# A change to a kernel

A Trainium2 kernel in raw Bass. Each change is traced through the code before it is run; then its result is given, and at the end why.

## The inputs

From the reference program:

~~~python
D_MODEL = 1024
BATCH = 1
SEQ = 4096
DEPTH = 1
CHUNK = 64
N_META = 16
WINDOW = 128
WIN_CHUNKS = WINDOW // CHUNK
HEAD_DIM = 64
N_Q_HEADS = 8
N_KV_HEADS = 2
Q_PER_KV = N_Q_HEADS // N_KV_HEADS
ATTN_WIDTH = N_Q_HEADS * HEAD_DIM
KV_WIDTH = N_KV_HEADS * HEAD_DIM
CONV_WIDTH = D_MODEL // 2
CONV_K = 3
N_BRANCH = 2
N_GROUPS = 4
EXPERTS_PER_GROUP = 8
N_EXPERTS = N_GROUPS * EXPERTS_PER_GROUP
TOP_K = 2
EXPERT_HIDDEN = D_MODEL // 2
LN_EPS = 1e-5
NEG_INF = -1e30
IN_WIDTHS = (ATTN_WIDTH, KV_WIDTH, KV_WIDTH, CONV_WIDTH, CONV_WIDTH, CONV_WIDTH, N_BRANCH * D_MODEL)
IN_COLS = sum(IN_WIDTHS)
IN_SPLITS = tuple(int(c) for c in np.cumsum(IN_WIDTHS)[:-1])
kernel_name = "hybrid_swa_sink_shortconv_hiermoe_deepnorm"
_drawn_inputs = setup_inputs
def setup_inputs(seed: int = 0) -> dict:
    key = jax.random.key(seed)
    ks = jax.random.split(key, 24)
    f32 = jnp.float32
    beta = (8.0 * DEPTH) ** -0.25
    nrm = lambda k, shape, s: jax.random.normal(k, shape, f32) * s
    D = D_MODEL
    col_scale = np.ones((IN_COLS,), np.float32)
    v0 = ATTN_WIDTH + KV_WIDTH
    col_scale[v0:v0 + KV_WIDTH] = beta
    w_in = nrm(ks[2], (DEPTH, D, IN_COLS), D ** -0.5) * jnp.asarray(col_scale)
    return {
        "x": nrm(ks[0], (BATCH, SEQ, D), 1.0),
        "meta_tokens": nrm(ks[1], (N_META, D), 1.0),
        "ln0_g": 1.0 + nrm(ks[3], (D,), 0.02),
        "ln0_b": nrm(ks[4], (D,), 0.02),
        "w_in": w_in,
        "attn_sinks": nrm(ks[5], (DEPTH, N_Q_HEADS), 1.0),
        "conv_w": nrm(ks[6], (DEPTH, CONV_K, CONV_WIDTH), CONV_K ** -0.5),
        "w_attn_out": nrm(ks[7], (DEPTH, ATTN_WIDTH, D), beta * ATTN_WIDTH ** -0.5),
        "w_conv_out": nrm(ks[8], (DEPTH, CONV_WIDTH, D), beta * CONV_WIDTH ** -0.5),
        "w_o": nrm(ks[9], (DEPTH, D, D), beta * D ** -0.5),
        "ln1_g": 1.0 + nrm(ks[10], (DEPTH, D), 0.02),
        "ln1_b": nrm(ks[11], (DEPTH, D), 0.02),
        "w_router_group": nrm(ks[12], (DEPTH, D, N_GROUPS), D ** -0.5),
        "b_router_group": nrm(ks[13], (DEPTH, N_GROUPS), 0.01),
        "w_router_expert": nrm(ks[14], (DEPTH, D, N_EXPERTS), D ** -0.5),
        "b_router_expert": nrm(ks[15], (DEPTH, N_EXPERTS), 0.01),
        "w_exp_gate": nrm(ks[16], (DEPTH, N_EXPERTS, D, EXPERT_HIDDEN), D ** -0.5),
        "w_exp_up": nrm(ks[17], (DEPTH, N_EXPERTS, D, EXPERT_HIDDEN), D ** -0.5),
        "w_exp_down": nrm(ks[18], (DEPTH, N_EXPERTS, EXPERT_HIDDEN, D), beta * EXPERT_HIDDEN ** -0.5),
        "ln2_g": 1.0 + nrm(ks[19], (DEPTH, D), 0.02),
        "ln2_b": nrm(ks[20], (DEPTH, D), 0.02),
    }
def setup_inputs(seed=0):
    import zlib
    import numpy as np
    out = dict(_drawn_inputs(seed))
    spreads = {}
    factors = {'meta_tokens': 64.0,
     'attn_sinks': 33.031,
     'b_router_group': 27.268,
     'b_router_expert': 22.361,
     'ln2_g': 8.065,
     'ln2_b': 8.377,
     'w_attn_out': 4.239}
    for name, (base, spread) in spreads.items():
        noise = np.random.default_rng([zlib.crc32(name.encode()), seed]).standard_normal(out[name].shape)
        drawn = base * np.exp(spread * noise) if base else spread * noise
        out[name] = __import__('jax').numpy.asarray(drawn.astype(out[name].dtype))
    for name, factor in factors.items():
        out[name] = (out[name] * factor).astype(out[name].dtype)
    return out
~~~

## The kernel

This version passes the check below. Parts that the changes do not touch are left out, as marked.

~~~python
import concourse.bass as bass
from concourse import mybir
from contextlib import ExitStack
import math
FP32 = mybir.dt.float32
F32R = mybir.dt.float32r
I32 = mybir.dt.int32
ALU = mybir.AluOpType
ACT = mybir.ActivationFunctionType
AX = mybir.AxisListType.X
P = 128
ALPHA = 2.0 ** 0.25
LN_EPS = 1e-5
# ... lines 14 to 19 left out
TOK = 512
TILES = TOK // P
def hold(eng, sem, value):
    eng.wait_ge(sem, value)
    eng.nop(nofuse=True)
def layernorm_stats(v, rows, x, stats, moments, ln_step, step0, ln_moments):
    half = x.shape[1] // 2
    v.bn_stats(stats[0:rows, 0, :], x[:, 0:half])
    v.bn_stats(stats[0:rows, 1, :], x[:, half:2 * half]).then_inc(ln_step, 1)
    hold(v, ln_step, step0 + 1)
    v.bn_aggr(moments[0:rows, :], stats[0:rows, :, :]).then_inc(ln_moments, 1)
# ... lines 31 to 34 left out
def mixer(nc, t, x, w_in, w_attn_out, w_conv_out, w_o, h1):
    D = x.shape[1]
    S = x.shape[0]
    KD = D // P
    BLOCKS = S // TOK
    AW = w_attn_out.shape[0]
    CW = w_conv_out.shape[0]
    KA, KC = AW // P, CW // P
    KVW = 128
    META = t["meta"].shape[0]
    PREV = META + CHUNK
    KEYS = PREV + P
# ... lines 47 to 55 left out
    strips = [("k", 0), ("v", 0)] + [("q", i) for i in range(PAIRS)]
# ... lines 57 to 62 left out
    N = len(strips)
    RAW = 5
# ... lines 65 to 76 left out
    NOUT = len(outputs)
# ... lines 78 to 96 left out
    with ExitStack() as ctx:
        def sb(name, shape, dt=FP32):
            return ctx.enter_context(nc.sbuf_tensor(name, shape, dt))
        def sem(name):
            return ctx.enter_context(nc.semaphore(name))
        raw = sb("raw", [P, RAW, D])
        w_hi = sb("w_hi", [P, 2, D], F32R)
        w_lo = sb("w_lo", [P, 2, D], F32R)
# ... lines 105 to 123 left out
        ident = sb("ident", [P, P])
        g0, b0 = sb("ln0_gain", [P, D]), sb("ln0_bias", [P, D])
        g1, b1 = sb("ln1_gain", [P, D]), sb("ln1_bias", [P, D])
        stats = sb("stats", [P, 2, 6])
        moments = sb("moments", [P, 2])
        rstd = sb("rstd", [P, 1])
        minus_half = sb("minus_half", [P, 1])
        top = sb("top", [P, 4])
# ... lines 132 to 155 left out
        banks = [ctx.enter_context(nc.psum_tensor(f"bank{i}", [P, TOK], FP32)) for i in range(8)]
        pj = banks[0:2]
        quad = banks[2:6]
        tp = banks[6:8]
        with ExitStack() as c1, nc.Block() as block:
            def sem1(name):
                return c1.enter_context(nc.semaphore(name))
# ... lines 163 to 166 left out
                sem1("ln_step"), sem1("ln_moments"), sem1("ln_rstd"), sem1("ln_normed"),
                sem1("ln_scaled"), sem1("ln_done"))
# ... lines 169 to 277 left out
            def _(pe):
# ... lines 279 to 294 left out
                for n, (kind, i) in enumerate(meta_strips):
# ... lines 296 to 302 left out
                    mm.then_inc(pj_ready, 1)
                    pe.wait_ge(pj_ready, n + 1)
                    pe.nop().then_inc(raw_used, 1)
        raw_in = [sem(f"raw_in{i}") for i in range(RAW)]
        x_in = [sem(f"x_in{i}") for i in range(TILES)]
        h1_out = [sem(f"h1_out{i}") for i in range(TILES)]
# ... lines 309 to 315 stand in the diff
        v_ready, v_taken = sem("v_ready"), sem("v_taken")
# ... lines 317 to 323 left out
        wo_ready, wo_taken = sem("wo_ready"), sem("wo_taken")
        hx_ready, hx_hi, hx_lo = sem("hx_ready"), sem("hx_hi"), sem("hx_lo")
        ln_step, ln_moments, ln_rstd, ln_normed, ln_scaled, ln_done = (
            sem("ln_step2"), sem("ln_moments2"), sem("ln_rstd2"), sem("ln_normed2"), sem("ln_scaled2"),
            sem("ln_done2"))
# ... lines 329 to 339 left out
        with nc.Block() as block:
# ... lines 341 to 382 left out
            def _(a):
                def split_hi(b, s):
                    a.wait_ge(raw_in[s % RAW], raw_uses(s, b))
                    a.wait_ge(strip_done, b * N + s + 1)
                    a.activation(w_hi[:, s % 2, :], raw[:, s % RAW, :], ACT.Copy).then_inc(hi_ready, 1)
                def take(b, s):
                    kind, i = strips[s]
                    n = out_no[(s, 0)]
# ... lines 391 to 397 stand in the diff
                        a.activation(vT[:, CHUNK:], got, ACT.Copy).then_inc(taken_act, 1)
                    elif kind == "q":
                        a.activation(qT[:, i, :], got, ACT.Copy).then_inc(taken_act, 1)
                    elif kind == "cc":
                        a.activation(work[0][:, 0:TOK], got, ACT.Copy).then_inc(taken_act, 1)
                    elif kind in ("ga", "gc"):
# ... lines 404 to 457 left out
            def _(v):
# ... lines 459 to 470 left out
                with v.Fori(0, BLOCKS) as b:
# ... lines 472 to 476 left out
                    def split_lo(s):
                        v.wait_ge(hi_ready, b * N + s + 1)
                        v.tensor_tensor(w_lo[:, s % 2, :], raw[:, s % RAW, :], w_hi[:, s % 2, :].bitcast(FP32),
# ... lines 480 to 486 stand in the diff
                        v.wait_ge(pj_taken[n % 2], b * (NOUT // 2) + n // 2 + 2)
                    v.tensor_copy(kT[:, 0:CHUNK], kT[:, TOK:TOK + CHUNK])
                    v.tensor_copy(vT[:, 0:CHUNK], vT[:, TOK:TOK + CHUNK]).then_inc(carried, 1)
                    split_lo(0)
                    for s, (kind, i) in enumerate(strips):
# ... lines 492 to 578 left out
                        if s in HX_AT:
                            q = HX_AT[s]
                            v.wait_ge(hx_hi, b * 2 * TILES + q + 1)
                            dst = (slice(None), slice(4 * (q % 2), 4 * (q % 2) + 4),
                                   slice((q // 2) * P, (q // 2 + 1) * P))
                            v.tensor_tensor(hT_lo[dst], tp[q % 2][:, :].rearrange("p (k c) -> p k c", k=4),
                                            hT_hi[dst].bitcast(FP32), ALU.subtract).then_inc(hx_lo, 1)
                        if kind == "wo" and i % 4 == 3:
                            half = i // 4
# ... lines 588 to 594 stand in the diff
                    assert steps[0] == DVE_STEPS
                v.wait_ge(wo_taken, BLOCKS * 2 * TILES + 1)
# ... lines 597 to 599 left out
            def _(pe):
                def product(out, hi, lo, x_hi, x_lo, first, last):
                    pe.matmul(out, hi, x_hi, start=first, stop=False)
                    pe.matmul(out, hi, x_lo, start=False, stop=False)
                    return pe.matmul(out, lo, x_hi, start=False, stop=last)
                with pe.Fori(0, BLOCKS) as b:
                    pe.wait_ge(hx_lo, b * 2 * TILES + 1)
                    for s, (kind, i) in enumerate(strips):
# ... lines 608 to 665 left out
                        if kind == "wo":
# ... lines 667 to 669 left out
                            for tt in range(TILES):
                                if half == 1 and kk == 0:
                                    pe.wait_ge(wo_taken, b * 2 * TILES + tt + 2)
                                toks = slice(tt * P, (tt + 1) * P)
                                for k in range(2):
                                    w = slice(k * TOK, (k + 1) * TOK)
# ... lines 676 to 688 stand in the diff
                            else:
                                parts = [(hT_hi, hT_lo, 0, KD)]
                            for part, (x_hi, x_lo, k0, ks) in enumerate(parts):
                                no = out_no[(s, part)]
                                pe.wait_ge(pj_taken[no % 2], b * (NOUT // 2) + no // 2 + 1)
                                for k in range(ks):
# ... lines 695 to 703 stand in the diff
                            if n == 1:
                                pe.wait_ge(v_taken, b * 2 + 2)
# ... lines 706 to 722 left out
def route(nc, t, h1, keep):
    S, D = h1.shape[0] - TOK, h1.shape[1]
    KD = D // P
    NT = S // P
    G, E = t["w_rg"].shape[1], t["w_re"].shape[1]
    EG = E // G
    L = G + E
    slot1, slot2, weight1, weight2, slot_token, bounds, slot_tiles = keep
    MT = slot_tiles
    RING = 4
    assert NT % RING == 0
    with ExitStack() as ctx:
        def sb(name, shape, dt=FP32):
            return ctx.enter_context(nc.sbuf_tensor(name, shape, dt))
        def sem(name):
            return ctx.enter_context(nc.semaphore(name))
# ... lines 739 to 742 left out
        ident = sb("r_ident", [P, P])
        before = sb("r_before", [P, P])
# ... lines 745 to 753 left out
        hot1, hot2, both = sb("r_hot1", [P, NT, E]), sb("r_hot2", [P, NT, E]), sb("r_both", [P, NT, E])
        best1, best2, tied = sb("r_best1", [P, NT]), sb("r_best2", [P, NT]), sb("r_tied", [P, NT])
        gap, gap_exp = sb("r_gap", [P, NT]), sb("r_gap_exp", [P, NT])
        earlier = sb("r_earlier", [P, NT, E])
        total = sb("r_total", [P, E])
        tiles_i, tiles_f = sb("r_tiles_i", [P, E], I32), sb("r_tiles_f", [P, E])
        upto, first = sb("r_upto", [P, E]), sb("r_first", [P, E])
# ... lines 761 to 763 left out
        OH = 4
        hot_lo, hot_hi = sb("r_hot_lo", [P, OH, P]), sb("r_hot_hi", [P, OH, MT])
        tp = [ctx.enter_context(nc.psum_tensor(f"r_tp{i}", [P, TOK], FP32)) for i in range(2)]
        lg = [ctx.enter_context(nc.psum_tensor(f"r_lg{i}", [P, L], FP32)) for i in range(2)]
        ranks = [ctx.enter_context(nc.psum_tensor(f"r_rank{i}", [P, TOK], FP32)) for i in range(2)]
        totals = [ctx.enter_context(nc.psum_tensor(f"r_totals{i}", [P, TOK], FP32)) for i in range(2)]
# ... lines 770 to 781 left out
        with nc.Block() as block:
# ... lines 783 to 831 left out
            def _(v):
# ... lines 833 to 893 left out
                link(v.tensor_tensor(total[:, :], earlier[:, NT - 1, :], tot(NT - 1), ALU.add))
                link(v.tensor_scalar(tiles_i[:, :], total[:, :], float(P - 1), None, ALU.add))
# ... lines 896 to 898 left out
                link(v.tensor_tensor_scan(upto[:, :], ones[:, 0:E], tiles_f[:, :], 0.0, ALU.mult, ALU.add))
# ... lines 900 to 906 stand in the diff
                    part = slice(q * half, (q + 1) * half)
                    link(v.tensor_tensor(earlier[:, part, :], earlier[:, part, :],
                                         ranks[q][:, :].rearrange("p (t e) -> p t e", e=E), ALU.add))
                link(v.tensor_tensor(earlier[:, :, :], earlier[:, :, :],
                                     first[:, :].unsqueeze(1).to_broadcast([P, NT, E]), ALU.add))
# ... lines 912 to 931 left out
            def _(pe):
# ... lines 933 to 957 left out
                for j in range(2 * NT):
# ... lines 959 to 962 left out
                    if j < 2 * NT - 1:
                        mm.then_inc(hots_used, 1)
                mm.then_inc(listed_up, 1)
def experts(nc, t, h1, ys, keep):
    D = h1.shape[1]
# ... lines 968 to 979 stand in the diff
            return ctx.enter_context(nc.sbuf_tensor(name, shape, dt))
        def sem(name):
            return ctx.enter_context(nc.semaphore(name))
        raw = sb("e_raw", [P, CH, D])
# ... lines 984 to 1004 stand in the diff
        y_ready = sem("e_y_ready")
        y_act, y_dve = sem("e_y_act"), sem("e_y_dve")
# ... lines 1007 to 1021 stand in the diff
                        sp.dma_start(ys[bass.ds(g * P, P), :], y[:, :]).then_inc(y_out, 16)
# ... lines 1023 to 1030 stand in the diff
                hold(sp, y_out, total * 16 + 16)
            @block.gpsimd
            def _(po):
                po.memset(filler[:, :], 0.0)
                po.memset(ident[:, :], 0.0).then_inc(ident_ready, 1)
                po.wait_ge(ident_ready, 1)
# ... lines 1037 to 1046 stand in the diff
                    po.indirect_dma_start(out=rows[:, :], out_offset=None, in_=h1[:, :],
# ... lines 1048 to 1053 stand in the diff
                def evacuate(count):
                    for half in range(2):
# ... lines 1056 to 1079 stand in the diff
            def _(v):
                def evacuate(hi_count):
                    for half in range(2):
                        v.wait_ge(t_hi, hi_count + half + 1)
# ... lines 1084 to 1113 stand in the diff
                        v.wait_ge(y_out, g * 16 + 16)
                        v.tensor_copy(y[:, TOK:2 * TOK], yp[1][:, :]).then_inc(y_dve, 1)
            @block.tensor
            def _(pe):
                def product(out, hi, lo, x_hi, x_lo, first, last):
                    pe.matmul(out, hi, x_hi, start=first, stop=False)
                    pe.matmul(out, hi, x_lo, start=False, stop=False)
                    return pe.matmul(out, lo, x_hi, start=False, stop=last)
                def transposes(rows_count):
                    pe.wait_ge(rows_in, rows_count)
                    for half in range(2):
                        for k in range(4):
                            c = (4 * half + k) * P
                            mm = pe.transpose(tp[half][:, k * P:(k + 1) * P], rows[:, c:c + P], ident[:, :])
                        mm.then_inc(t_ready, 1)
# ... lines 1129 to 1160 stand in the diff
    slot1, slot2, weight1, weight2, slot_token, bounds, MT = keep
    RING = 4
    with ExitStack() as ctx:
        def sb(name, shape, dt=FP32):
            return ctx.enter_context(nc.sbuf_tensor(name, shape, dt))
        def sem(name):
            return ctx.enter_context(nc.semaphore(name))
        y1, y2 = sb("c_y1", [P, RING, D]), sb("c_y2", [P, RING, D])
        h = sb("c_h", [P, RING, D])
        gain, shift = sb("c_gain", [P, D]), sb("c_bias", [P, D])
        stats, moments, rstd = sb("c_stats", [P, 2, 6]), sb("c_moments", [P, 2]), sb("c_rstd", [P, 1])
        minus_half = sb("c_minus_half", [P, 1])
        index = sb("c_index", [P, RING, 2], I32)
        consts_in = sem("c_consts_in")
        h_in = [sem(f"c_h_in{i}") for i in range(RING)]
        y_in = [sem(f"c_y_in{i}") for i in range(RING)]
        stored = [sem(f"c_stored{i}") for i in range(RING)]
        index_set, summed = sem("c_index_set"), sem("c_summed")
        scaled_h, sum1 = sem("c_scaled_h"), sem("c_sum1")
        ln_step, ln_moments, ln_rstd, ln_normed, ln_scaled, ln_done = (
            sem("c_ln_step"), sem("c_ln_moments"), sem("c_ln_rstd"), sem("c_ln_normed"), sem("c_ln_scaled"),
            sem("c_ln_done"))
        half_set = sem("c_half_set")
        with nc.Block() as block:
            @block.sync
            def _(sp):
                sp.dma_start(gain[:, :], t["ln2_g"].unsqueeze(0).to_broadcast([P, D])).then_inc(consts_in, 16)
                sp.dma_start(shift[:, :], t["ln2_b"].unsqueeze(0).to_broadcast([P, D])).then_inc(consts_in, 16)
                with sp.Fori(0, NT // RING) as i:
                    for u in range(RING):
                        hold(sp, stored[u], i * 16 + 16)
                        sp.dma_start(h[:, u, :], h1[bass.ds(i * RING * P + TOK + u * P, P), :]).then_inc(h_in[u], 16)
            @block.scalar
            def _(a):
                with a.Fori(0, NT // RING) as i:
                    for u in range(RING):
                        a.wait_ge(h_in[u], i * 16 + 16)
                        a.activation(h[:, u, :], h[:, u, :], ACT.Copy, scale=ALPHA).then_inc(scaled_h, 1)
                        if u:
                            a.wait_ge(ln_done, i * RING + u)
                            a.dma_start(out[bass.ds(i * RING * P + (u - 1) * P, P), :], h[:, u - 1, :])\
                             .then_inc(stored[u - 1], 16)
                    a.wait_ge(ln_done, i * RING + RING)
                    a.dma_start(out[bass.ds(i * RING * P + (RING - 1) * P, P), :], h[:, RING - 1, :])\
                     .then_inc(stored[RING - 1], 16)
                for u in range(RING):
                    a.wait_ge(stored[u], (NT // RING + 1) * 16)
            @block.gpsimd
            def _(po):
                def gather(i, u, n):
                    hold(po, summed, n + 1)
                    for q, slot in enumerate((slot1, slot2)):
                        po.tensor_copy(index[:, u, q:q + 1], slot[:, bass.ds(i * RING + u, 1)]).then_inc(index_set, 1)
                    hold(po, index_set, 2 * n + 2)
                    for q, y in enumerate((y1, y2)):
                        po.indirect_dma_start(out=y[:, u, :], out_offset=None, in_=ys[:, :],
                                              in_offset=bass.IndirectOffsetOnAxis(ap=index[:, u, q:q + 1], axis=0))\
                          .then_inc(y_in[u], 16)
                po.memset(minus_half[:, :], -0.5).then_inc(half_set, 1)
                po.wait_ge(half_set, 1)
                po.wait_ge(consts_in, 32)
                with po.Fori(0, NT // RING) as i:
                    for u in range(RING):
                        gather(i, u, i * RING + u)
                    for u in range(RING):
                        n = i * RING + u
                        hold(po, ln_moments, n + 1)
                        po.tensor_scalar(rstd[:, :], moments[:, 1:2], LN_EPS, None, ALU.add).then_inc(ln_rstd, 1)
                        po.wait_ge(ln_rstd, 2 * n + 1)
                        po.tensor_tensor(rstd[:, :], rstd[:, :], minus_half[:, :], ALU.pow).then_inc(ln_rstd, 1)
                        po.wait_ge(ln_normed, n + 1)
                        po.tensor_tensor(h[:, u, :], h[:, u, :], gain[:, :], ALU.mult).then_inc(ln_scaled, 1)
                        po.wait_ge(ln_scaled, n + 1)
                        po.tensor_tensor(h[:, u, :], h[:, u, :], shift[:, :], ALU.add).then_inc(ln_done, 1)
            @block.vector
            def _(v):
                v.sem_inc(summed, RING)
                for u in range(RING):
                    v.sem_inc(stored[u], 16)
                with v.Fori(0, NT // RING) as i:
                    for u in range(RING):
                        n = i * RING + u
                        v.wait_ge(scaled_h, n + 1)
                        v.wait_ge(y_in[u], i * 32 + 32)
                        tile = bass.ds(n, 1)
                        v.scalar_tensor_tensor(out=h[:, u, :], in0=y1[:, u, :], scalar=weight1[:, tile],
                                               in1=h[:, u, :], op0=ALU.mult, op1=ALU.add).then_inc(sum1, 1)
                        v.wait_ge(sum1, n + 1)
                        v.scalar_tensor_tensor(out=h[:, u, :], in0=y2[:, u, :], scalar=weight2[:, tile],
                                               in1=h[:, u, :], op0=ALU.mult, op1=ALU.add).then_inc(summed, 1)
                        v.wait_ge(summed, n + RING + 1)
                        layernorm_stats(v, P, h[:, u, :], stats, moments, ln_step, n, ln_moments)
                        v.wait_ge(ln_moments, n + 1)
                        v.wait_ge(ln_rstd, 2 * n + 2)
                        v.tensor_scalar(h[:, u, :], h[:, u, :], moments[:, 0:1], rstd[:, 0:1],
                                        ALU.subtract, ALU.mult).then_inc(ln_normed, 1)
def encoder_block(nc, x, meta_tokens, ln0_g, ln0_b, w_in, attn_sinks, conv_w, w_attn_out, w_conv_out, w_o,
                  ln1_g, ln1_b, w_router_group, b_router_group, w_router_expert, b_router_expert,
                  w_exp_gate, w_exp_up, w_exp_down, ln2_g, ln2_b, out):
    x2, out2 = x[0], out[0]
    S, D = x2.shape
    E = w_router_expert.shape[2]
    NT = S // P
    slot_tiles = 2 * NT + E + 1
    slot_tiles += slot_tiles % 2
    t = dict(meta=meta_tokens, ln0_g=ln0_g, ln0_b=ln0_b, ln1_g=ln1_g[0], ln1_b=ln1_b[0], ln2_g=ln2_g[0],
             ln2_b=ln2_b[0], sinks=attn_sinks[0], conv_w=conv_w[0], w_rg=w_router_group[0],
             b_rg=b_router_group[0], w_re=w_router_expert[0], b_re=b_router_expert[0],
             w_gate=w_exp_gate[0], w_up=w_exp_up[0], w_down=w_exp_down[0])
    h1 = nc.dram_tensor("h1_rows", [TOK + S, D], FP32).ap()
    ys = nc.dram_tensor("expert_rows", [slot_tiles * P, D], FP32).ap()
    mixer(nc, t, x2, w_in[0], w_attn_out[0], w_conv_out[0], w_o[0], h1)
    with ExitStack() as ctx:
# ... lines 1274 to 1280 stand in the diff
        combine(nc, t, h1, ys, out2, keep)
# ... lines 1282 to 1300 left out
~~~

## The check

Each version is built for the chip and then run in the instruction-level simulator with its race detector on. The run must end, and the outputs must be finite and agree with the reference within bounds. A version can fail by a data race, a semaphore race, a deadlock, NaN or inf, wrong values, a read of memory that it has not written, or a refusal by the build. The simulator fills memory that was never written with NaN and refuses most reads of bytes that still belong to an earlier tile.

## Change 1, to the kernel above

~~~diff
--- before.py
+++ after.py
@@ -309,7 +309,7 @@
         hi_ready = sem("hi_ready")
         lo_ready = sem("lo_ready")
         strip_done = sem("strip_done")
-        out_ready = sem("out_ready")
+        branch_ready = sem("branch_ready")
         pj_taken = [sem(f"pj_taken{i}") for i in range(2)]
         carried = sem("carried")
         vbt_ready = sem("vbt_ready")
@@ -391,7 +391,7 @@
                     got, taken_act = pj[n % 2][:, :], pj_taken[n % 2]
                     if kind in ("k", "v"):
                         a.wait_ge(carried, b + 1)
-                    a.wait_ge(out_ready, b * NOUT + n + 1)
+                    a.wait_ge(strip_done, b * N + s + 3)
                     if kind == "k":
                         a.activation(kT[:, CHUNK:], got, ACT.Copy).then_inc(taken_act, 1)
                     elif kind == "v":
@@ -480,7 +480,10 @@
                                         ALU.subtract).then_inc(lo_ready, 1)
                     def output(s, part=0):
                         n = out_no[(s, part)]
-                        v.wait_ge(out_ready, b * NOUT + n + 1)
+                        if strips[s][0] == "out" and part == 0:
+                            v.wait_ge(branch_ready, b * KD + strips[s][1] + 1)
+                        else:
+                            v.wait_ge(strip_done, b * N + s + 3)
                         return pj[n % 2][:, :], pj_taken[n % 2], b * (NOUT // 2) + n // 2 + 2
                     def taken_by_act(s):
                         n = out_no[(s, 0)]
@@ -588,7 +591,10 @@
                             if half == 0:
                                 v.wait_ge(h_copied, b * TILES + TILES)
                             for tt in range(TILES):
-                                v.wait_ge(wo_ready, b * 2 * TILES + half * TILES + tt + 1)
+                                if tt == TILES - 1:
+                                    v.wait_ge(strip_done, b * N + s + 3)
+                                else:
+                                    v.wait_ge(wo_ready, (b * 2 + half) * (TILES - 1) + tt + 1)
                                 part = h[:, tt, half * TOK:(half + 1) * TOK]
                                 v.scalar_tensor_tensor(out=part, in0=part, scalar=ALPHA, in1=quad[tt][:, :],
                                                        op0=ALU.mult, op1=ALU.add).then_inc(wo_taken, 1)
@@ -676,13 +682,10 @@
                                     mm = product(quad[tt][:, :], mT_hi[:, 2 * kk + k, toks], mT_lo[:, 2 * kk + k, toks],
                                                  w_hi[:, s % 2, w], w_lo[:, s % 2, w],
                                                  kk == 0 and k == 0, kk == 3 and k == 1)
-                                if kk == 3:
+                                if tt == TILES - 1:
+                                    mm.then_inc(strip_done, 1)
+                                elif kk == 3:
                                     mm.then_inc(wo_ready, 1)
-                            if kk == 3:
-                                pe.wait_ge(wo_ready, b * 2 * TILES + half * TILES + TILES)
-                                pe.sem_inc(strip_done, 1)
-                            else:
-                                mm.then_inc(strip_done, 1)
                         else:
                             if kind == "out":
                                 parts = [(oT_hi, oT_lo, 0, KA), (zT_hi, zT_lo, KA, KC)]
@@ -695,9 +698,7 @@
                                     w = slice((k0 + k) * P, (k0 + k + 1) * P)
                                     mm = product(pj[no % 2][:, :], w_hi[:, s % 2, w], w_lo[:, s % 2, w],
                                                  x_hi[:, k, :], x_lo[:, k, :], k == 0, k == ks - 1)
-                                mm.then_inc(out_ready, 1)
-                            pe.wait_ge(out_ready, b * NOUT + no + 1)
-                            pe.sem_inc(strip_done, 1)
+                                mm.then_inc(strip_done if part == len(parts) - 1 else branch_ready, 1)
                         if 1 <= n <= UNITS:
                             buf = (n - 1) % 2
                             pe.wait_ge(p_ready, b * UNITS + n)
@@ -900,7 +901,9 @@
                 link(v.tensor_tensor(first[:, :], upto[:, :], tiles_f[:, :], ALU.subtract))
                 v.tensor_copy(bounds[:, 0, :], first[:, :])
                 v.tensor_copy(bounds[:, 1, :], upto[:, :])
-                v.tensor_scalar(bounds[:, 2, :], upto[:, E - 1:E].to_broadcast([P, E]), -16.0, 16.0 * MT,
+                v.tensor_scalar(bounds[:, 2, 0:E - 1], upto[:, 0:E - 1], -1.0, None, ALU.add)
+                v.memset(bounds[:, 2, E - 1:E], MT)
+                v.tensor_scalar(bounds[:, 3, :], upto[:, E - 1:E].to_broadcast([P, E]), -16.0, 16.0 * MT,
                                 ALU.mult, ALU.add)
                 link(v.tensor_scalar(first[:, :], first[:, :], float(P), None, ALU.mult))
                 for q in range(2):
@@ -968,12 +971,14 @@
     E, _, F = t["w_gate"].shape
     KD, KF = D // P, F // P
     slot1, slot2, weight1, weight2, slot_token, bounds, MT = keep
-    CH = 2 * KF + KF
+    GC = KD * F // D
+    CH = 3 * GC
+    KC = KD // GC
     def chunk(e, c):
-        if c < 2 * KF:
-            w, j = t["w_gate"] if c % 2 == 0 else t["w_up"], c // 2
-            return w[bass.ds(e, 1), :, j * P:(j + 1) * P].rearrange("o (k p) n -> p (o k) n", p=P)
-        j = c - 2 * KF
+        if c < 2 * GC:
+            w, j = (t["w_gate"], c) if c < GC else (t["w_up"], c - GC)
+            return w[bass.ds(e, 1), j * KC * P:(j + 1) * KC * P, :].rearrange("o (k p) n -> p (o k) n", p=P)
+        j = c - 2 * GC
         return t["w_down"][bass.ds(e, 1), j * P:(j + 1) * P, :].rearrange("o p n -> p (o n)")
     with ExitStack() as ctx:
         def sb(name, shape, dt=FP32):
@@ -984,21 +989,22 @@
         w_hi, w_lo = sb("e_w_hi", [P, CH, D], F32R), sb("e_w_lo", [P, CH, D], F32R)
         rows = sb("e_rows", [P, D])
         xT_hi, xT_lo = sb("e_xT_hi", [P, KD, P], F32R), sb("e_xT_lo", [P, KD, P], F32R)
-        act = sb("e_act", [P, 2, P])
-        prod = sb("e_prod", [P, 2, P])
+        act = sb("e_act", [P, F])
+        prod = sb("e_prod", [P, F])
         aT_hi, aT_lo = sb("e_aT_hi", [P, KF, P], F32R), sb("e_aT_lo", [P, KF, P], F32R)
         y = sb("e_y", [P, D])
         index = sb("e_index", [P, 1], I32)
         filler = sb("e_filler", [P, D])
         ident = sb("e_ident", [P, P])
-        gu = [ctx.enter_context(nc.psum_tensor(f"e_gu{i}", [P, TOK], FP32)) for i in range(2)]
-        tp = [ctx.enter_context(nc.psum_tensor(f"e_tp{i}", [P, TOK], FP32)) for i in range(2)]
-        yp = [ctx.enter_context(nc.psum_tensor(f"e_yp{i}", [P, TOK], FP32)) for i in range(2)]
+        bank = [ctx.enter_context(nc.psum_tensor(f"e_bank{i}", [P, TOK], FP32)) for i in range(7)]
+        gate_p, up_p, aT_p, tp, yp = bank[0], bank[1], bank[2], bank[3:5], bank[5:7]
         raw_in = [sem(f"e_raw_in{c}") for c in range(CH)]
         hi_ready, lo_ready = sem("e_hi_ready"), sem("e_lo_ready")
-        gu_ready = sem("e_gu_ready")
-        act_ready, gu_taken = sem("e_act_ready"), sem("e_gu_taken")
-        a_step, a_ready = sem("e_a_step"), sem("e_a_ready")
+        gate_ready = sem("e_gate_ready")
+        up_ready = sem("e_up_ready")
+        act_ready = sem("e_act_ready")
+        prod_ready = sem("e_prod_ready")
+        aT_up, aT_himade, a_ready = sem("e_aT_up"), sem("e_aT_himade"), sem("e_a_ready")
         rows_in, index_set = sem("e_rows_in"), sem("e_index_set")
         t_ready = sem("e_t_ready")
         t_hi, t_lo = sem("e_t_hi"), sem("e_t_lo")
@@ -1007,15 +1013,21 @@
         y_out = sem("e_y_out")
         filled = sem("e_filled")
         ident_ready = sem("e_ident_ready")
+        def tiles_of(eng, e):
+            return [eng.value_load(bounds[0:1, q, bass.ds(e, 1)], min_val=0, max_val=top)
+                    for q, top in ((0, MT - 1), (1, MT - 1), (2, MT))]
         with nc.Block() as block:
             @block.sync
             def _(sp):
+                def load(e, c):
+                    dst = raw[:, c, :]
+                    if c < 2 * GC:
+                        dst = dst.rearrange("p (k n) -> p k n", k=KC)
+                    sp.dma_start(dst, chunk(e, c)).then_inc(raw_in[c], 16)
                 for c in range(CH):
-                    sp.dma_start(raw[:, c, :].rearrange("p (k n) -> p k n", k=KD) if c < 2 * KF else raw[:, c, :],
-                                 chunk(0, c)).then_inc(raw_in[c], 16)
+                    load(0, c)
                 def stores(e):
-                    lo = sp.value_load(bounds[0:1, 0, bass.ds(e, 1)], min_val=0, max_val=MT - 1)
-                    hi = sp.value_load(bounds[0:1, 1, bass.ds(e, 1)], min_val=0, max_val=MT - 1)
+                    lo, hi, _ = tiles_of(sp, e)
                     with sp.Fori(lo, hi) as g:
                         hold(sp, y_act, g + 2)
                         hold(sp, y_dve, g + 2)
@@ -1023,8 +1035,7 @@
                 with sp.Fori(0, E - 1) as e:
                     for c in range(CH):
                         hold(sp, lo_ready, e * CH + c + 1)
-                        sp.dma_start(raw[:, c, :].rearrange("p (k n) -> p k n", k=KD) if c < 2 * KF else raw[:, c, :],
-                                     chunk(e + 1, c)).then_inc(raw_in[c], 16)
+                        load(e + 1, c)
                     stores(e)
                 stores(E - 1)
                 total = sp.value_load(bounds[0:1, 1, E - 1:E], min_val=1, max_val=MT - 1)
@@ -1037,10 +1048,8 @@
                 po.affine_select(out=ident[:, :], in_=ident[:, :], compare_op=ALU.not_equal, fill=1.0, base=0,
                                  pattern=[[-1, P]], channel_multiplier=1).then_inc(ident_ready, 1)
                 total = po.value_load(bounds[0:1, 1, E - 1:E], min_val=1, max_val=MT - 1)
-                unfilled = po.value_load(bounds[0:1, 2, 0:1], min_val=16, max_val=16 * MT)
-                with po.Fori(total, MT) as g:
-                    po.dma_start(ys[bass.ds(g * P, P), :], filler[:, :]).then_inc(filled, 16)
-                with po.Fori(0, total + 1) as g:
+                unfilled = po.value_load(bounds[0:1, 3, 0:1], min_val=16, max_val=16 * MT)
+                def gather(g):
                     hold(po, t_ready, g * 2 + 2)
                     po.tensor_copy(index[:, :], slot_token[:, bass.ds(g, 1)]).then_inc(index_set, 1)
                     hold(po, index_set, g + 1)
@@ -1048,6 +1057,10 @@
                                           in_offset=bass.IndirectOffsetOnAxis(ap=index[:, 0:1], axis=0))\
                       .then_inc(rows_in, 16)
                     hold(po, rows_in, g * 16 + 16)
+                with po.Fori(0, total + 1) as g:
+                    gather(g)
+                with po.Fori(total, MT) as g:
+                    po.dma_start(ys[bass.ds(g * P, P), :], filler[:, :]).then_inc(filled, 16)
                 hold(po, filled, unfilled)
             @block.scalar
             def _(a):
@@ -1056,24 +1069,32 @@
                         a.wait_ge(t_ready, count + half + 1)
                         a.activation(xT_hi[:, 4 * half:4 * half + 4, :],
                                      tp[half][:, :].rearrange("p (k c) -> p k c", k=4), ACT.Copy).then_inc(t_hi, 1)
+                def split_hi(e, c):
+                    a.wait_ge(raw_in[c], e * 16 + 16)
+                    a.activation(w_hi[:, c, :], raw[:, c, :], ACT.Copy).then_inc(hi_ready, 1)
+                for c in range(GC):
+                    a.wait_ge(raw_in[c], 16)
+                    a.activation(w_hi[:, c, :], raw[:, c, :], ACT.Copy).then_inc(hi_ready, 1)
                 evacuate(2)
                 with a.Fori(0, E) as e:
-                    lo = a.value_load(bounds[0:1, 0, bass.ds(e, 1)], min_val=0, max_val=MT - 1)
-                    hi = a.value_load(bounds[0:1, 1, bass.ds(e, 1)], min_val=0, max_val=MT - 1)
-                    for c in range(CH):
-                        a.wait_ge(raw_in[c], e * 16 + 16)
-                        if c < 2 * KF:
-                            if c % 2 == 0:
-                                a.wait_ge(gu_ready, lo * KF + c // 2 + 1)
-                        elif c == 2 * KF:
-                            a.wait_ge(y_ready, lo * 2 + 2)
-                        a.activation(w_hi[:, c, :], raw[:, c, :], ACT.Copy).then_inc(hi_ready, 1)
+                    lo, hi, swap = tiles_of(a, e)
+                    a.wait_ge(up_ready, lo + 1)
+                    for c in range(GC, 2 * GC):
+                        split_hi(e, c)
+                    a.wait_ge(y_ready, lo * 2 + 2)
+                    for c in range(2 * GC, CH):
+                        split_hi(e, c)
                     with a.Fori(lo, hi) as g:
+                        a.wait_ge(gate_ready, g + 1)
+                        a.activation(act[:, :], gate_p[:, :], ACT.Silu).then_inc(act_ready, 1)
+                        with a.If(g == swap):
+                            for c in range(GC):
+                                split_hi(e + 1, c)
                         for j in range(KF):
-                            a.wait_ge(gu_ready, g * KF + KF + j + 1)
-                            a.activation(act[:, j % 2, :], gu[j % 2][:, 0:P], ACT.Silu).then_inc(act_ready, 1)
+                            a.wait_ge(aT_up, g * KF + j + 1)
+                            a.activation(aT_hi[:, j, :], aT_p[:, j * P:(j + 1) * P], ACT.Copy).then_inc(aT_himade, 1)
                         evacuate(g * 2 + 4)
-                        a.wait_ge(y_ready, g * 2 + 4)
+                        a.wait_ge(y_ready, g * 2 + 3)
                         a.wait_ge(y_out, g * 16 + 16)
                         a.activation(y[:, 0:TOK], yp[0][:, :], ACT.Copy).then_inc(y_act, 1)
             @block.vector
@@ -1084,30 +1105,36 @@
                         part = slice(4 * half, 4 * half + 4)
                         v.tensor_tensor(xT_lo[:, part, :], tp[half][:, :].rearrange("p (k c) -> p k c", k=4),
                                         xT_hi[:, part, :].bitcast(FP32), ALU.subtract).then_inc(t_lo, 1)
-                v.sem_inc(gu_ready, KF)
-                v.sem_inc(gu_taken, 2)
+                def split_lo(e, c):
+                    v.wait_ge(hi_ready, e * CH + c + 1)
+                    v.tensor_tensor(w_lo[:, c, :], raw[:, c, :], w_hi[:, c, :].bitcast(FP32), ALU.subtract)\
+                     .then_inc(lo_ready, 1)
+                v.sem_inc(up_ready, 1)
+                v.sem_inc(act_ready, 1)
                 v.sem_inc(t_ready, 2)
                 v.sem_inc(y_ready, 2)
                 v.sem_inc(y_act, 1)
                 v.sem_inc(y_dve, 1)
                 v.sem_inc(y_out, 16)
+                for c in range(GC):
+                    split_lo(0, c)
                 evacuate(0)
                 with v.Fori(0, E) as e:
-                    lo = v.value_load(bounds[0:1, 0, bass.ds(e, 1)], min_val=0, max_val=MT - 1)
-                    hi = v.value_load(bounds[0:1, 1, bass.ds(e, 1)], min_val=0, max_val=MT - 1)
-                    for c in range(CH):
-                        v.wait_ge(hi_ready, e * CH + c + 1)
-                        v.tensor_tensor(w_lo[:, c, :], raw[:, c, :], w_hi[:, c, :].bitcast(FP32), ALU.subtract)\
-                         .then_inc(lo_ready, 1)
+                    lo, hi, swap = tiles_of(v, e)
+                    for c in range(GC, CH):
+                        split_lo(e, c)
                     with v.Fori(lo, hi) as g:
+                        with v.If(g == swap):
+                            for c in range(GC):
+                                split_lo(e + 1, c)
+                        v.wait_ge(act_ready, g + 2)
+                        v.wait_ge(up_ready, g + 2)
                         for j in range(KF):
-                            v.wait_ge(act_ready, g * KF + j + 1)
-                            v.tensor_tensor(prod[:, j % 2, :], gu[j % 2][:, P:2 * P], act[:, j % 2, :], ALU.mult)\
-                             .then_inc(gu_taken, 1)
-                            v.wait_ge(gu_taken, g * KF + j + 3)
-                            v.tensor_copy(aT_hi[:, j, :], prod[:, j % 2, :]).then_inc(a_step, 1)
-                            v.wait_ge(a_step, g * KF + j + 1)
-                            v.tensor_tensor(aT_lo[:, j, :], prod[:, j % 2, :], aT_hi[:, j, :].bitcast(FP32),
+                            part = slice(j * P, (j + 1) * P)
+                            v.tensor_tensor(prod[:, part], up_p[:, part], act[:, part], ALU.mult).then_inc(prod_ready, 1)
+                        for j in range(KF):
+                            v.wait_ge(aT_himade, g * KF + j + 1)
+                            v.tensor_tensor(aT_lo[:, j, :], aT_p[:, j * P:(j + 1) * P], aT_hi[:, j, :].bitcast(FP32),
                                             ALU.subtract).then_inc(a_ready, 1)
                         evacuate(g * 2 + 2)
                         v.wait_ge(y_ready, g * 2 + 4)
@@ -1129,32 +1156,37 @@
                 pe.wait_ge(ident_ready, 2)
                 transposes(16)
                 with pe.Fori(0, E) as e:
-                    lo = pe.value_load(bounds[0:1, 0, bass.ds(e, 1)], min_val=0, max_val=MT - 1)
-                    hi = pe.value_load(bounds[0:1, 1, bass.ds(e, 1)], min_val=0, max_val=MT - 1)
+                    lo, hi, _ = tiles_of(pe, e)
                     with pe.Fori(lo, hi) as g:
                         pe.wait_ge(t_lo, g * 2 + 2)
-                        for j in range(KF):
-                            pe.wait_ge(lo_ready, e * CH + 2 * j + 2)
-                            pe.wait_ge(gu_taken, g * KF + j + 1)
-                            for m in range(2):
-                                for k in range(KD):
-                                    w = slice(k * P, (k + 1) * P)
-                                    mm = product(gu[j % 2][:, m * P:(m + 1) * P], w_hi[:, 2 * j + m, w],
-                                                 w_lo[:, 2 * j + m, w], xT_hi[:, k, :], xT_lo[:, k, :],
-                                                 k == 0, k == KD - 1)
-                            mm.then_inc(gu_ready, 1)
+                        pe.wait_ge(act_ready, g + 1)
+                        for out, c0, ready in ((gate_p, 0, gate_ready), (up_p, GC, up_ready)):
+                            for k in range(KD):
+                                c = c0 + k // KC
+                                w = slice((k % KC) * F, (k % KC + 1) * F)
+                                if k % KC == 0:
+                                    pe.wait_ge(lo_ready, e * CH + c + 1)
+                                mm = product(out[:, :], xT_hi[:, k, :], xT_lo[:, k, :], w_hi[:, c, w], w_lo[:, c, w],
+                                             k == 0, k == KD - 1)
+                            mm.then_inc(ready, 1)
                         transposes(g * 16 + 32)
                         pe.wait_ge(y_act, g + 1)
                         pe.wait_ge(y_dve, g + 1)
-                        for j in range(KF):
-                            pe.wait_ge(lo_ready, e * CH + 2 * KF + j + 1)
-                            pe.wait_ge(a_ready, g * KF + j + 1)
-                            for half in range(2):
-                                w = slice(half * TOK, (half + 1) * TOK)
-                                mm = product(yp[half][:, :], aT_hi[:, j, :], aT_lo[:, j, :],
-                                             w_hi[:, 2 * KF + j, w], w_lo[:, 2 * KF + j, w], j == 0, j == KF - 1)
-                                if j == KF - 1:
-                                    mm.then_inc(y_ready, 1)
+                        for q in range(KF + 1):
+                            if q < KF:
+                                pe.wait_ge(prod_ready, g * KF + q + 1)
+                                part = slice(q * P, (q + 1) * P)
+                                pe.transpose(aT_p[:, part], prod[:, part], ident[:, :]).then_inc(aT_up, 1)
+                            if q:
+                                j = q - 1
+                                pe.wait_ge(lo_ready, e * CH + 2 * GC + j + 1)
+                                pe.wait_ge(a_ready, g * KF + j + 1)
+                                for half in range(2):
+                                    w = slice(half * TOK, (half + 1) * TOK)
+                                    mm = product(yp[half][:, :], aT_hi[:, j, :], aT_lo[:, j, :],
+                                                 w_hi[:, 2 * GC + j, w], w_lo[:, 2 * GC + j, w], j == 0, j == KF - 1)
+                                    if j == KF - 1:
+                                        mm.then_inc(y_ready, 1)
 def combine(nc, t, h1, ys, out, keep):
     S, D = out.shape
     NT = S // P
@@ -1274,7 +1306,7 @@
         def sb(name, shape, dt=FP32):
             return ctx.enter_context(nc.sbuf_tensor(name, shape, dt))
         keep = (sb("slot1", [P, NT], I32), sb("slot2", [P, NT], I32), sb("weight1", [P, NT]),
-                sb("weight2", [P, NT]), sb("slot_token", [P, slot_tiles], I32), sb("bounds", [P, 3, E], I32),
+                sb("weight2", [P, NT]), sb("slot_token", [P, slot_tiles], I32), sb("bounds", [P, 4, E], I32),
                 slot_tiles)
         route(nc, t, h1, keep)
         experts(nc, t, h1, ys, keep)
~~~

### Trace

1. Hunks in order.
- Mixer: `out_ready` becomes `branch_ready`; ScalarE `take` and VectorE `output` wait `strip_done >= b*N+s+3`; the last `wo` tile signals `strip_done`; PE's `wait_ge`/`sem_inc` pairs go.
- Route: `bounds` gets 4 rows; row 2 is `upto-1` with `MT` in the last column; the old row 2 moves to row 3.
- Experts: `GC = 8*512/1024 = 4`, `CH = 12`, `KC = 2`; chunks 0-3 gate, 4-7 up, 8-11 down; `act`, `prod` become [P, 512]; 7 banks: `gate_p`, `up_p`, `aT_p`, `tp` (2), `yp` (2); new semaphores `gate_ready`, `up_ready`, `prod_ready`, `aT_up`, `aT_himade`.
- SP: `load`, `tiles_of`. Pool: gather loop before filler loop.
- ScalarE, VectorE: gate chunks of expert e+1 are split inside `If(g == swap)`; `aT_hi`, `aT_lo` are made from `aT_p`.
- PE: gate and up products, transposes into `aT_p` interleaved with down products.

2. `strip_done` count. Non-`wo` strip: one increment, on the last part. `wo` strip: one, at `tt == TILES-1`. One per strip, as before. The unchanged `split_hi` waits `b*N+s+1` before overwriting `w_hi[:, s % 2]`, which needs strip s-2 done, that is s-1 increments; a preset of 2 makes that `s+1`. Strip s done is then `s+1+2 = b*N+s+3`, the new value. The preset line is left out; the printed wait agrees with it.

3. `branch_ready`: only `out` strips have two parts, so one increment each; the wait `b*KD + i + 1` fits KD = 8 such strips with i = 0..7. The list of `out` strips is left out. `wo_ready`: at `kk == 3`, tt = 0, 1, 2 give 3 per half; b=0, half=1, tt=0 waits 3+1 = 4; b=7, half=1, tt=2 waits 45+3 = 48 = 8*2*3. The removed PE wait only turned completion into a count, which the matmul's own increment now gives.

4. Route writes. `bounds[:, 2, 0:31]`, `bounds[:, 2, 31:32]` and row 3 are disjoint VectorE writes, after a `link` on `first`; the first and the last of them read `upto`. MT = 64+33 = 97, made 98. `tiles_of` bound for row 2 is `min_val=0`; if expert 0 had no tile, `upto-1` would be -1, under that bound. Held for step 8.

5. Non-empty expert, weights. Chunk c of gate holds rows `c*256..`, laid as 2 x 512 columns; PE reads k = 5 at `c = c0+2`, `w = 512:1024`, row block 5. Correct. `product(out, xT_hi, xT_lo, w_hi, w_lo)` forms hi·hi, hi·lo, lo·hi into [128 tokens, 512], one bank each. `hi_ready` order: 4 before the loop, 8 at the head of e=0, 4 at swap (13..16 = `1*12+c+1`), matching `split_lo`. The swap overwrite of `w_hi[:, 0:4]` follows `gate_ready >= g+1` on the last tile of e; `w_lo` follows through `hi_ready`. SP reloads chunks of e+1 after `lo_ready`, before `stores(e)`, so the swap's `raw_in >= 32` can be met. This closes whenever `lo < hi`.

6. `prod`, `gate_p`, `up_p`. `gate_p` rewrite: `act_ready >= g+1` with preset 1 means Silu of g-1 finished. `up_p` rewrite and `prod` rewrite: PE of tile g-1 waited `prod_ready` up to `g*4`; VectorE's `prod` write for g follows its `aT_himade` waits of g-1, which follow the transposes. `act` rewrite follows `gate_ready`, itself behind those `prod_ready` waits. All ordered.

7. `aT_p`, one bank, three engines. Run g = 0 on PE:
- q=0: `prod_ready >= 1`, transpose into `aT_p[:, 0:128]`, `aT_up` = 1.
- q=1: `prod_ready >= 2`, transpose into `aT_p[:, 128:256]`; only afterwards `pe.wait_ge(a_ready, 1)`.
- ScalarE j=0: `aT_up >= 1`, then `a.activation(aT_hi[:, 0, :], aT_p[:, 0:128], Copy)`.
Is the q=1 transpose ordered against that read? Its waits are `prod_ready` only; VectorE raises all four `prod_ready` before any `aT_himade` wait. Neither side waits on the other. Both cover all 128 partitions of `bank[2]`.
- VectorE j=0: `aT_himade >= 1`, reads `aT_p[:, 0:128]`. ScalarE j=1 waits only `aT_up >= 2` and reads `aT_p[:, 128:256]`; no wait on `a_ready`. Two readers in one bank.
- q=2: the transpose into columns 256:384 comes after `a_ready >= 1` but before `a_ready >= 2`, so it is unordered with both j=1 reads.
The Trainium skill, "PSUM — Partial Sum Buffer", states that two different engines on one bank and quadrant collide even at disjoint columns, reads against reads included, and that guards must go by bank. The old `evacuate` differs: both `tp` readers wait for the whole bank (`t_ready`, then `t_hi`). The missing order is structural and is present on the first tile processed.

8. Empty experts. `b_router_group` is scaled to about 0.27 and `b_router_expert` to about 0.22, against logits of spread about 1 (normalised h1, weights D^-0.5). With 8192 assignments over 32 experts, about 256 each, an expert with no token is unlikely. If expert e < 31 had no tile, the swap would be skipped, `hi_ready` would fall 4 short and `split_lo` and SP's `lo_ready` hold would hang. The tile-count lines 896-898 are left out. Whether an expert with no token has no tile cannot be settled from the printed lines.

9. Remaining places. `y_ready >= g*2+3` (preset 2) is the half-0 group of tile g; ScalarE reads `yp[0]` while PE ends `yp[1]`, another bank; the `w_hi` down rewrite waits `lo*2+2`, both halves. Up chunks wait `up_ready >= lo+1`, tile lo-1 done with preset 1. Last expert: swap = 98 never equals g, so chunk e+1 = 32 is never split. Pool: fillers write `ys` rows `total..97`, disjoint from the stores `g < total`; `filled` reaches `16*(98-total)`. The transposes are fp32 SBUF into fp32 PSUM, legal; PSUM use is 7 of 8 banks; SBUF grows by 2 KiB in `act` and `prod` on a base near 170 KiB. Whether the builder accepts `If(g == swap)` and registers for three loads per engine cannot be settled from the printed lines.

10. Weighing. The mixer and route counts close, subject to unprinted presets. The first fault is in `experts`, tile g = 0: PE writes `aT_p[:, 128:256]` with no order against ScalarE's read of `aT_p[:, 0:128]`, and ScalarE and VectorE then read that bank unordered. The missing order holds on every schedule. The empty-expert hang ranks below, as it would need an expert with no tile, which the printed lines do not show. The forecast is a PSUM bank conflict; a pass remains only if the detector goes by bytes alone.

Verdict before the run: it fails with a data race (chance of passing: 17 in 100).

### Result

The version failed with a data race.

~~~text
PsumBankConflict: PSUM bank conflict (core 0): Activation READ(e_bank2) and the earlier PE WRITE(e_bank2) both use PSUM bank 2, partitions 0-31, and nothing orders them: the earlier instruction is PE instruction #12350 and engine Activation is only synchronized with PE instructions through #12349.
Prior Instruction I-6093 :  PE Matmult wait:S[e_prod_ready]>=R[PE_tmp_6090] out=[dt.float32@e_bank2_set+128:[[512, 128], [1, 128]]] in=[dt.float32@e_ident_set:[[128, 128], [1, 128]], dt.float32@e_prod_set+128:[[512, 128], [1, 128]]] start_tensor_calc=True stop_tensor_calc=True is_transpose=True tile_size=(128, 128) tile_position=(0, 0)  update:S[e_aT_up]++1
Current Instruction I-5707 : ACT Activation wait:S[e_aT_up]>=R[Activation_tmp_5704] out=[dt.float32r@e_aT_hi_set:[[512, 128], [1, 128]]] in=[dt.float32@e_bank2_set:[[512, 128], [1, 128]], 0, 1, 0] func=ActivationFunctionType.Copy  update:S[e_aT_himade]++1
~~~

## Trying a fix

Step 7 found it: PE #12350 is the q=1 transpose into `e_bank2+128`; ScalarE's j=0 read is synchronized only through #12349, the q=0 transpose. Alternating two banks by `j % 2` lets the existing `a_ready` wait guard each reuse and keeps the interleaving.

~~~diff
--- before.py
+++ after.py
@@ -997,6 +997,6 @@
         filler = sb("e_filler", [P, D])
         ident = sb("e_ident", [P, P])
-        bank = [ctx.enter_context(nc.psum_tensor(f"e_bank{i}", [P, TOK], FP32)) for i in range(7)]
-        gate_p, up_p, aT_p, tp, yp = bank[0], bank[1], bank[2], bank[3:5], bank[5:7]
+        bank = [ctx.enter_context(nc.psum_tensor(f"e_bank{i}", [P, TOK], FP32)) for i in range(8)]
+        gate_p, up_p, aT_p, tp, yp = bank[0], bank[1], bank[2:4], bank[4:6], bank[6:8]
         raw_in = [sem(f"e_raw_in{c}") for c in range(CH)]
         hi_ready, lo_ready = sem("e_hi_ready"), sem("e_lo_ready")
@@ -1093,5 +1093,5 @@
                         for j in range(KF):
                             a.wait_ge(aT_up, g * KF + j + 1)
-                            a.activation(aT_hi[:, j, :], aT_p[:, j * P:(j + 1) * P], ACT.Copy).then_inc(aT_himade, 1)
+                            a.activation(aT_hi[:, j, :], aT_p[j % 2][:, j * P:(j + 1) * P], ACT.Copy).then_inc(aT_himade, 1)
                         evacuate(g * 2 + 4)
                         a.wait_ge(y_ready, g * 2 + 3)
@@ -1135,5 +1135,5 @@
                         for j in range(KF):
                             v.wait_ge(aT_himade, g * KF + j + 1)
-                            v.tensor_tensor(aT_lo[:, j, :], aT_p[:, j * P:(j + 1) * P], aT_hi[:, j, :].bitcast(FP32),
+                            v.tensor_tensor(aT_lo[:, j, :], aT_p[j % 2][:, j * P:(j + 1) * P], aT_hi[:, j, :].bitcast(FP32),
                                             ALU.subtract).then_inc(a_ready, 1)
                         evacuate(g * 2 + 2)
@@ -1177,5 +1177,5 @@
                                 pe.wait_ge(prod_ready, g * KF + q + 1)
                                 part = slice(q * P, (q + 1) * P)
-                                pe.transpose(aT_p[:, part], prod[:, part], ident[:, :]).then_inc(aT_up, 1)
+                                pe.transpose(aT_p[q % 2][:, part], prod[:, part], ident[:, :]).then_inc(aT_up, 1)
                             if q:
                                 j = q - 1
~~~

Transpose q goes to the other bank from q-1; before it returns to the bank of q-2, PE has waited for `a_ready` of q-2, which follows both readers. ScalarE at j+1 and VectorE at j then read different banks. PSUM rises to eight banks, all of them, as in `mixer`. The outputs have not been compared yet; they seem unlikely to fail. Chance of passing: 85 in 100.

The patched version stopped with an error in the simulator.

~~~text
RuntimeError: Attempt to update semaphore #123 c_half_set but uncleared and last updated by mpj_taken
~~~

### A second try, on top of the first

The run shows the first cause was right: the bank conflict is gone, and a fault it hid now shows. `combine` increments `half_set` (#123), which still holds counts from `mpj_taken`. `half_set` is the last semaphore `combine` allocates, so numbers likely ran out and wrapped to a used one. Change 1 replaced five names in `experts` (`gu_ready`, `act_ready`, `gu_taken`, `a_step`, `a_ready`) with seven; the mixer swap and `CH` of 12 add none, nor did the bank patch. A repair must drop two. `gate_ready` and `aT_up` both go from PE to ScalarE; `prod_ready` and `a_ready` both go from VectorE to PE. None has a preset, so each pair can share one count, with 5 and 8 increments a tile. That restores the passing total in the same function.

~~~diff
--- before.py
+++ after.py
@@ -1004,6 +1004,5 @@
         up_ready = sem("e_up_ready")
         act_ready = sem("e_act_ready")
-        prod_ready = sem("e_prod_ready")
-        aT_up, aT_himade, a_ready = sem("e_aT_up"), sem("e_aT_himade"), sem("e_a_ready")
+        aT_himade, a_ready = sem("e_aT_himade"), sem("e_a_ready")
         rows_in, index_set = sem("e_rows_in"), sem("e_index_set")
         t_ready = sem("e_t_ready")
@@ -1086,5 +1085,5 @@
                         split_hi(e, c)
                     with a.Fori(lo, hi) as g:
-                        a.wait_ge(gate_ready, g + 1)
+                        a.wait_ge(gate_ready, g * (KF + 1) + 1)
                         a.activation(act[:, :], gate_p[:, :], ACT.Silu).then_inc(act_ready, 1)
                         with a.If(g == swap):
@@ -1092,5 +1091,5 @@
                                 split_hi(e + 1, c)
                         for j in range(KF):
-                            a.wait_ge(aT_up, g * KF + j + 1)
+                            a.wait_ge(gate_ready, g * (KF + 1) + j + 2)
                             a.activation(aT_hi[:, j, :], aT_p[j % 2][:, j * P:(j + 1) * P], ACT.Copy).then_inc(aT_himade, 1)
                         evacuate(g * 2 + 4)
@@ -1132,5 +1131,5 @@
                         for j in range(KF):
                             part = slice(j * P, (j + 1) * P)
-                            v.tensor_tensor(prod[:, part], up_p[:, part], act[:, part], ALU.mult).then_inc(prod_ready, 1)
+                            v.tensor_tensor(prod[:, part], up_p[:, part], act[:, part], ALU.mult).then_inc(a_ready, 1)
                         for j in range(KF):
                             v.wait_ge(aT_himade, g * KF + j + 1)
@@ -1175,11 +1174,11 @@
                         for q in range(KF + 1):
                             if q < KF:
-                                pe.wait_ge(prod_ready, g * KF + q + 1)
+                                pe.wait_ge(a_ready, g * (2 * KF) + q + 1)
                                 part = slice(q * P, (q + 1) * P)
-                                pe.transpose(aT_p[q % 2][:, part], prod[:, part], ident[:, :]).then_inc(aT_up, 1)
+                                pe.transpose(aT_p[q % 2][:, part], prod[:, part], ident[:, :]).then_inc(gate_ready, 1)
                             if q:
                                 j = q - 1
                                 pe.wait_ge(lo_ready, e * CH + 2 * GC + j + 1)
-                                pe.wait_ge(a_ready, g * KF + j + 1)
+                                pe.wait_ge(a_ready, g * (2 * KF) + KF + j + 1)
                                 for half in range(2):
                                     w = slice(half * TOK, (half + 1) * TOK)
~~~

With five names again, `half_set` should get the number it had in the passing version. Per tile PE counts the gate group, then four transposes; VectorE counts four products, then four `aT_lo` pieces, so every threshold names the same instruction as before. One producer and one waiting engine per count leave no new semaphore race. `experts` has run to its end with the bank patch; what remains is `combine` and the comparison of values, not yet reached. Chance of passing: 88 in 100.

The patched version passed the check.

The run confirms that both message faults are gone and the values agree, not that numbers wrapped: that stays likely, resting on allocation behaviour that is not printed. The second try's sentence that a repair must drop two is not shown: neither merge was tested alone, and clearing the number before it is used again was not tried. The patches cure both faults and keep the interleaving; the eighth bank is the price. The patched version was not run on a chip.

## Why change 1 failed

Two engines on one PSUM bank and quadrant need an order, even at disjoint columns. The rule comes from the Trainium skill, "PSUM — Partial Sum Buffer". Before the change, `aT_hi` and `aT_lo` were both made from `prod` in SBUF. The shared banks `gu[j % 2]` went from PE to ScalarE to VectorE through `gu_ready` and `act_ready`, and back to PE through `gu_taken`.

The second rule is about counts. A semaphore number that is used again under a new name must stand at 0 first, since a leftover count can let a wait such as `po.wait_ge(half_set, 1)` pass early. Semaphores are a fixed stock, so one added in `experts` can shift the numbers given out in `combine`. The kernel before the change allocated two fewer and passed.

On a chip, overlapping accesses raise `PSUM_COLLISION`, status 1004, with mostly wrong reads (not run).

The trace in hindsight. Step 7 decided it and holds. The message gives no tile number, so g = 0 in step 10 is likely only. Step 9 added up PSUM and SBUF but not semaphores, so the second fault went unseen. Steps 2 and 3 rested on the unprinted `strip_done` preset and `out` strip list; step 8 rested on an estimate of the routing and on unprinted tile counts. The run reaching `experts` settles step 9's doubt about the builder accepting `If(g == swap)` and the three loads. The message settles step 10's doubt: the detector goes by bank. The pass of the patched version shows that step 8's hang did not arise for these inputs.

To carry over. When a change packs several PE outputs into column slices of one PSUM bank and lets ScalarE or VectorE read a slice as soon as it is signalled, check that each PE write and each access by the other engine in that bank and quadrant is ordered against that read, either complete before it starts or waiting for it to complete. Disjoint columns do not separate them. Count the semaphores that a change adds as well as its banks and bytes.
